# A change to a kernel

A Trainium2 kernel in Tile. Each change is traced through the code before it is run; then its result is given, and at the end why.

## The inputs

From the reference program:

~~~python
D_MODEL = 1024
BATCH = 1
SEQ = 1024
DEPTH = 1
D_MIX = D_MODEL
RET_WIDTH = D_MIX // 2
RET_HEADS = 4
RET_HEAD_DIM = RET_WIDTH // RET_HEADS
RET_CHUNK = 128
ROPE_BASE = 10000.0
SSM_WIDTH = D_MIX - RET_WIDTH
SSM_GROUP = 16
SSM_GROUPS = SSM_WIDTH // SSM_GROUP
SSM_STATE = 64
DT_MIN = 1e-3
DT_MAX = 1e-1
D_FF = 4 * D_MODEL
NORM_EPS = 1e-6
IN_COLS = 4 * RET_WIDTH + SSM_WIDTH
kernel_name = "hymba_retnet_s5_sandwich_block"
_first_inputs = setup_inputs
~~~

The reference program's inputs, by name, type and shape:

~~~text
x: float32 [1, 1024, 1024]
norm_mix_pre: float32 [1, 1024]
norm_mix_post: float32 [1, 1024]
w_in: float32 [1, 1024, 2560]
ret_gn_gain: float32 [1, 512]
ssm_lambda_re: float32 [1, 32, 64]
ssm_lambda_im: float32 [1, 32, 64]
ssm_log_dt: float32 [1, 32]
ssm_b_re: float32 [1, 32, 64, 16]
ssm_b_im: float32 [1, 32, 64, 16]
ssm_c_re: float32 [1, 32, 16, 64]
ssm_c_im: float32 [1, 32, 16, 64]
ssm_d: float32 [1, 512]
w_glu: float32 [1, 512, 1024]
w_out: float32 [1, 1024, 1024]
norm_mlp_pre: float32 [1, 1024]
norm_mlp_post: float32 [1, 1024]
w_ff1: float32 [1, 1024, 4096]
w_ff2: float32 [1, 4096, 1024]
~~~

## The kernel

This version passes the check below.

~~~python
import math
import bisect
import re
from contextlib import ExitStack
import numpy as np
import concourse.bacc as _bacc
import concourse.bass as bass
import concourse.tile as tile
from concourse import mybir
from concourse._compat import with_exitstack
from concourse.bass_utils import run_bass_kernel_spmd
from concourse.masks import make_identity
F32 = mybir.dt.float32
F32R = mybir.dt.float32r
I32 = mybir.dt.int32
AF = mybir.ActivationFunctionType
ALU = mybir.AluOpType
MUL, ADD, SUB = ALU.mult, ALU.add, ALU.subtract
PSUM = bass.MemoryType.PSUM
DRAM = bass.MemoryType.DRAM
P = 128
D = 1024
L = 1024
KB = D // P
T = 8
NCH = L // P
H = 4
G = 32
GC = 16
FB = 32
EPS = 1e-6
BUFS = {"x": 8, "rawwu": 8, "rawwqkg": 3, "rawwva": 3, "rawwvb": 3, "rawwglu": 3, "rawwo": 3,
        "raww": 4, "msq": 4, "xr": 4}
NSMALL = 1336
MAGIC = 12582912.0
LOG_GAMMA = tuple(
    float.fromhex(v)
    for v in ("-0x1.0415d8p-5", "-0x1.98ea76p-7", "-0x1.4355dcp-8", "-0x1.004016p-9")
)
@with_exitstack
def hybrid_block_kernel(ctx, tc, x, gain, wu, wv, wqkg, wglu, wout, wff1, wff2, lam, bc, dsk,
                        rope, dmask, xi, zeta, sgn, edge, out):
    nc = tc.nc
    V, S, GP, TE = nc.vector, nc.scalar, nc.gpsimd, nc.tensor
    cp = ctx.enter_context(tc.tile_pool(name="cp", bufs=1))
    u2 = ctx.enter_context(tc.tile_pool(name="u2"))
    dr = ctx.enter_context(tc.tile_pool(name="dr", bufs=1, space=DRAM))
    pa = ctx.enter_context(tc.tile_pool(name="pa", bufs=4, space=PSUM))
    pm = ctx.enter_context(tc.tile_pool(name="pm", bufs=3, space=PSUM))
    pt = ctx.enter_context(tc.tile_pool(name="pt", bufs=1, space=PSUM))
    def half(name, dt=F32, shape=(P, 512)):
        tag = re.sub("[0-9_]+", "", name)
        return u2.tile(list(shape), dt, tag=tag, name=name, bufs=BUFS.get(tag))
    def acc_ps(name, shape=(P, 512)):
        return pa.tile(list(shape), F32, tag="acc", name=name)
    def mi_ps(name, shape=(P, 512)):
        return pm.tile(list(shape), F32, tag="mi", name=name)
    small = cp.tile([P, NSMALL], F32, tag="small", name="small")
    used = [0]
    def st_ps(name):
        return pt.tile([P, 512], F32, tag="st", name=name)
    def const(name, shape, dt=F32):
        n = int(np.prod(shape[1:]))
        n8 = -(-n // 8) * 8
        o = used[0]
        used[0] += n8
        assert used[0] <= NSMALL, used[0]
        r = small[0:shape[0], o:o + n]
        if dt != F32:
            r = r.bitcast(dt)
        if len(shape) == 3:
            r = r.rearrange("p (a b) -> p a b", b=shape[2])
        return r
    rings = {}
    def ring(tag, shape, bufs):
        if tag not in rings:
            rings[tag] = [[const(f"{tag}{i}", shape) for i in range(bufs)], 0]
        r = rings[tag]
        r[1] += 1
        return r[0][r[1] % bufs]
    clock, marks, stat, last = [0.0], [], [None], [None]
    gate_info = mybir.DependencyInfo(mybir.DependencyClass.NoSync, mybir.DependencyReason.SCHED_ONLY)
    def mm(out_, lhsT, rhs, cost, **kw):
        r = TE.matmul(out_, lhsT, rhs, **kw)
        if stat[0] is not None:
            tc.add_manual_dep(r.ins, stat[0].ins.name, gate_info, reason="in order")
            stat[0] = None
        marks.append((clock[0], r.ins))
        clock[0] += cost
        return r
    def load(dst, src, lead=None):
        r = nc.sync.dma_start(dst, src)
        if lead is not None:
            i = bisect.bisect_right(marks, clock[0] - lead, key=lambda m: m[0]) - 1
            if i >= 0:
                tc.add_manual_dep(r.ins, marks[i][1].name, gate_info, reason="load no earlier")
    def split(hi, lo, src, scale=None):
        if scale is None:
            S.activation(hi, src, AF.Copy)
            V.tensor_tensor(lo, src, hi.bitcast(F32), op=SUB)
        else:
            S.activation(hi, src, AF.Copy, scale=scale)
            V.scalar_tensor_tensor(lo, src, scale, hi.bitcast(F32), op0=MUL, op1=SUB)
    def split_new(name, src, scale=None, shape=(P, 512)):
        hi, lo = half("hi_" + name, F32R, shape), half("lo_" + name, F32R, shape)
        split(hi, lo, src, scale)
        return hi, lo
    def mm3(ps, a, b, first, last):
        (ah, al), (bh, bl) = a, b
        c = 0.216 * ps.free_size() / 512
        mm(ps, ah, bh, c, start=first, stop=False)
        mm(ps, ah, bl, c, start=False, stop=False)
        mm(ps, al, bh, c, start=False, stop=last)
    hs = [slice(0, 512), slice(512, 1024)]
    def wload(name, src, lead=22.0):
        r = []
        for i in range(2):
            raw = half(f"raw_{name}_{i}")
            load(raw, src[:, hs[i]], lead)
            r.append(split_new(f"{name}_{i}", raw))
        return r
    def wblk(w, k):
        o = (k % 4) * P
        return tuple(z[:, o:o + P] for z in w[k // 4])
    gains = const("gains", [P, 36])
    load(gains, gain)
    g_pre, g_post = gains[:, 0:8], gains[:, 8:16]
    g_mpre, g_mpost = gains[:, 16:24], gains[:, 24:32]
    ones2 = const("ones2", [P, 2])
    V.memset(ones2, 1.0)
    mhalf = const("mhalf", [P, 8])
    V.memset(mhalf, -0.5)
    ident = const("ident", [P, P])
    make_identity(nc, ident)
    hT, wus, xacc = [], [], [half("xacc0"), half("xacc1")]
    def x_half(k, hf):
        xr = half(f"x_{k}{hf}")
        load(xr, x[k][:, hs[hf]])
        r = split_new(f"h{k}{hf}", xr, g_pre[:, k:k + 1])
        if k == 0:
            S.activation(xacc[hf], xr, AF.Square)
        else:
            S.activation(xr, xr, AF.Square)
            GP.tensor_tensor(xacc[hf], xacc[hf], xr, op=ADD)
        return r
    for k in range(KB):
        h0 = x_half(k, 0)
        if k % 2 == 0:
            wus += wload(f"wu{k}", wu[k // 2])
        hT.append([h0])
    for k in range(KB):
        hT[k].append(x_half(k, 1))
    lm = const("lm", [P, 3, G])
    load(lm, lam)
    sg_ = const("sgn_t", [P, 2])
    load(sg_, sgn)
    s_pm, s_mp = sg_[:, 0:1], sg_[:, 1:2]
    ed = const("ed", [GC, GC])
    load(ed, edge)
    dk = const("dk", [GC, G])
    load(dk, dsk)
    bcs = [half(f"bc{i}", shape=(P, G, GC)) for i in range(4)]
    for i in range(4):
        load(bcs[i], bc[:, i])
    a_b, b_b, a_c, b_c = bcs
    def rstd(name, sums, n):
        t = ring("rt", (P, 4), 3)[:, 0:n]
        V.tensor_scalar(t, sums, 1.0 / D, EPS, op0=MUL, op1=ADD)
        r = ring("rr", (P, 4), 4)[:, 0:n]
        GP.tensor_tensor(r, t, mhalf[:, 0:n], op=ALU.pow)
        return r
    def in_place(gen):
        n, last[0] = len(marks), None
        next(gen, None)
        stat[0] = last[0]
        if stat[0] is not None:
            tc.add_manual_dep(stat[0].ins, marks[n - 1][1].name, gate_info, reason="in order")
    def norm_sums(name, parts, n, bank=st_ps):
        ps = bank(f"ns_{name}")
        for i, a in enumerate(parts):
            for j in range(n):
                last[0] = TE.matmul(ps[:, 2 * j:2 * j + 2], a[:, j * P:(j + 1) * P], ones2,
                                    start=(i + j == 0), stop=(i == len(parts) - 1 and j == n - 1))
        return rstd(name, ps[:, 0:2 * n].rearrange("p (j two) -> p j two", two=2)[:, :, 0], n)
    def norm_bcast(name, r, n, bank=st_ps):
        pb = bank(f"nb_{name}")
        for j in range(n):
            last[0] = TE.matmul(pb[:, j * P:(j + 1) * P], r[:, j:j + 1].to_broadcast([P, P]), ident,
                                start=True, stop=True)
        return pb[:, 0:n * P]
    ud = dr.tile([T, 512, P], F32, name="ud")
    yd = dr.tile([T, GC, G, P], F32, name="yd")
    xs = dr.tile([KB, P, L], F32, name="xs")
    R, rv = [], []
    for hf in range(2):
        n64 = slice(hf * 64, hf * 64 + 64)
        pss = [acc_ps(f"u_{hf}_{b}") for b in range(4)]
        for k in range(KB):
            for b in range(4):
                mm3(pss[b], tuple(z[:, b * P:(b + 1) * P] for z in wus[k]), hT[k][hf],
                    k == 0, k == KB - 1)
        us = [half(f"us_{hf}{b}") for b in range(4)]
        for b in range(4):
            S.activation(us[b], pss[b], AF.Copy)
        rr = norm_sums(f"x{hf}", [xacc[hf]], 4)
        rv.append(rr)
        R.append(half(f"R{hf}"))
        S.activation(R[hf], norm_bcast(f"x{hf}", rr, 4), AF.Copy)
        for b in range(4):
            uT = half(f"uT_{hf}{b}", shape=(P, T, 64))
            V.tensor_tensor(uT.rearrange("p t n -> p n t"), us[b].rearrange("p (n t) -> p n t", t=T),
                            R[hf].rearrange("p (n t) -> p n t", t=T), op=MUL)
            load(ud[:, b * P:(b + 1) * P, n64].rearrange("t c n -> c t n"), uT)
    def sm(name, shape=(P, G), dt=F32):
        return const(name, shape, dt)
    def ts(o, a, s1, op0, s2=None, op1=None):
        if op1 is None:
            V.tensor_scalar(o, a, s1, None, op0=op0)
        else:
            V.tensor_scalar(o, a, s1, s2, op0=op0, op1=op1)
    def tt(o, a, b, op):
        V.tensor_tensor(o, a, b, op=op)
    def stt(o, a, s, b, op0, op1):
        V.scalar_tensor_tensor(o, a, s, b, op0=op0, op1=op1)
    def horner(q, v, cs):
        ts(q, v, cs[0], MUL)
        for c in cs[1:]:
            stt(q, q, c, v, ADD, MUL)
    def cmul(e1, e2, o_r, o_i, ar, ai, br, bi, tr, ti):
        e1.tensor_tensor(o_r, ar, br, op=MUL)
        e1.tensor_tensor(tr, ai, bi, op=MUL)
        e1.tensor_tensor(o_r, o_r, tr, op=SUB)
        e2.tensor_tensor(o_i, ar, bi, op=MUL)
        e2.tensor_tensor(ti, ai, br, op=MUL)
        e2.tensor_tensor(o_i, o_i, ti, op=ADD)
    t0, t1, t2 = sm("t0"), sm("t1"), sm("t2")
    dt_, q = sm("dt"), sm("q")
    ts(t0, lm[:, 2], -150.0, ALU.max, 100.0, ALU.min)
    ts(t1, t0, 1.0 / math.log(2.0), MUL, MAGIC, ADD)
    ts(t1, t1, MAGIC, SUB)
    ln2_hi = 0.693359375
    stt(t0, t1, -ln2_hi, t0, MUL, ADD)
    stt(t0, t1, ln2_hi - math.log(2.0), t0, MUL, ADD)
    horner(q, t0, [1.0 / math.factorial(i) for i in range(8, 0, -1)])
    ts(t1, t1, 127.0, ADD, 0.0, ALU.max)
    ts(t1, t1, 255.0, ALU.min, 8388608.0, MUL)
    ti = sm("ti", dt=I32)
    V.tensor_copy(ti, t1)
    stt(dt_, q, 1.0, ti.bitcast(F32), ADD, MUL)
    lre, e, an = sm("lre"), sm("e"), sm("an")
    ts(lre, lm[:, 0], -1e-4, ALU.min)
    lim = lm[:, 1]
    tt(t0, lre, dt_, MUL)
    ts(t0, t0, -100.0, ALU.max, 1.0 / 256.0, MUL)
    horner(e, t0, [1.0 / math.factorial(i) for i in range(7, 0, -1)])
    for _ in range(8):
        stt(e, e, 2.0, e, ADD, MUL)
    tt(an, lim, dt_, MUL)
    ts(t1, an, 1.0 / (2.0 * math.pi), MUL, MAGIC, ADD)
    ts(t1, t1, MAGIC, SUB)
    rest = 2.0 * math.pi
    for bits in (6, 14, 22):
        part = round(rest * 2.0 ** bits) / 2.0 ** bits
        stt(an, t1, -part, an, MUL, ADD)
        rest -= part
    stt(an, t1, -rest, an, MUL, ADD)
    ts(an, an, 0.25, MUL)
    tt(t0, an, an, MUL)
    sn, cm = sm("sn"), sm("cm")
    horner(q, t0, [1.0 / 362880, -1.0 / 5040, 1.0 / 120, -1.0 / 6])
    stt(sn, q, 1.0, an, ADD, MUL)
    horner(cm, t0, [-1.0 / 3628800, 1.0 / 40320, -1.0 / 720, 1.0 / 24, -0.5])
    def double_angle():
        stt(t1, cm, 1.0, sn, ADD, MUL)
        stt(cm, sn, -2.0, sn, MUL, MUL)
        ts(sn, t1, 2.0, MUL)
    double_angle()
    double_angle()
    pw, qw, vw, t8 = (half(n, shape=(P, 2, T, G)) for n in ("pw", "qw", "vw", "t8"))
    pr, pi = pw[:, 0], pw[:, 1]
    qr, qi, vr, vi = qw[:, 0], qw[:, 1], vw[:, 0], vw[:, 1]
    lb_r, lb_i = sm("lbr"), pi[:, 0]
    stt(t0, e, 1.0, cm, ADD, MUL)
    tt(lb_r, t0, e, ADD)
    stt(lb_i, e, 1.0, sn, ADD, MUL)
    ts(pr[:, 0], lb_r, 1.0, ADD)
    kr, ki = qr[:, 0], qi[:, 0]
    tt(t0, lre, lre, MUL)
    tt(t1, lim, lim, MUL)
    tt(t0, t0, t1, ADD)
    V.reciprocal(t0, t0)
    tt(t1, lb_r, lre, MUL)
    tt(t2, lb_i, lim, MUL)
    tt(t1, t1, t2, ADD)
    tt(kr, t1, t0, MUL)
    tt(t1, lb_i, lre, MUL)
    tt(t2, lb_r, lim, MUL)
    tt(t1, t1, t2, SUB)
    tt(ki, t1, t0, MUL)
    def double_up(r, i, j, w, n):
        sh = [P, n, G]
        cmul(V, V, r[:, w:w + n], i[:, w:w + n], r[:, 0:n], i[:, 0:n],
             r[:, w - 1:w].to_broadcast(sh), i[:, w - 1:w].to_broadcast(sh),
             t8[:, 0, 0:n], t8[:, 1, 0:n])
    for w in (1, 2, 4):
        double_up(pr, pi, 1, w, w)
    sh7 = [P, T - 1, G]
    cmul(V, V, qr[:, 1:T], qi[:, 1:T], pr[:, 0:T - 1], pi[:, 0:T - 1],
         qr[:, 0:1].to_broadcast(sh7), qi[:, 0:1].to_broadcast(sh7),
         t8[:, 0, 0:T - 1], t8[:, 1, 0:T - 1])
    ts(qi, qi, s_mp, MUL)
    ts(vr, pr, s_pm, MUL)
    ts(vi, pi, -1.0, MUL)
    for _ in range(3):
        stt(e, e, 2.0, e, ADD, MUL)
        double_angle()
    rho = sm("rho")
    ts(rho, e, 1.0, ADD)
    fa_r, fa_i = half("fa_r", shape=(P, 16, G)), half("fa_i", shape=(P, 16, G))
    fb = half("fb", shape=(P, 2, T, G))
    ts(t0, cm, 1.0, ADD)
    tt(t1, t0, t0, MUL)
    tt(t2, sn, sn, MUL)
    tt(t1, t1, t2, ADD)
    ts(t1, t1, -0.5, MUL, 1.5, ADD)
    tt(fa_r[:, 0], t0, t1, MUL)
    tt(t0, sn, t1, MUL)
    ts(fa_i[:, 0], t0, s_mp, MUL)
    for w in (1, 2, 4, 8):
        double_up(fa_r, fa_i, 1, w, w)
    fbr, fbi = fb[:, 0], fb[:, 1]
    V.memset(fbr[:, 0], 1.0)
    V.memset(fbi[:, 0], 0.0)
    V.tensor_copy(fbr[:, 1], fa_r[:, 15])
    V.tensor_copy(fbi[:, 1], fa_i[:, 15])
    for w, n in ((1, 1), (2, 2), (4, 2)):
        double_up(fbr[:, 1:], fbi[:, 1:], 1, w, n)
    double_up(fbr[:, 1:], fbi[:, 1:], 1, 6, 1)
    cs = half("cs", shape=(P, G, GC))
    ts(cs, a_c, s_pm, MUL)
    de = half("de", shape=(P, G, GC))
    GP.tensor_tensor(de[0:GC], dk.unsqueeze(2).to_broadcast([GC, G, GC]),
                     ed.unsqueeze(1).to_broadcast([GC, G, GC]), op=MUL)
    s3 = (P, 4, P)
    s4 = (P, 4, T, GC)
    def ssm_part(ei):
        g0 = ei * 4
        gs = slice(g0, g0 + 4)
        UT = half(f"UT{ei}", shape=s3)
        for m in range(T):
            load(UT[m * GC:(m + 1) * GC],
                 ud[T - 1 - m, ei * 64:(ei + 1) * 64, :].rearrange("(g c) n -> c g n", c=GC))
        def outer(dst, a, lr, b, li, nm):
            tmp = half(f"tmp{nm}{ei}", shape=s4)
            def bx(m):
                return m[:, gs].unsqueeze(2).to_broadcast(list(s4))
            def by(m):
                return m[:, :, gs].rearrange("p m g -> p g m").unsqueeze(3).to_broadcast(list(s4))
            V.tensor_tensor(dst, bx(a), by(lr), op=MUL)
            GP.tensor_tensor(tmp, bx(b), by(li), op=MUL)
            V.tensor_tensor(dst, dst, tmp, op=ADD)
        W = half(f"W{ei}", shape=s4)
        outer(W, a_b, qr, b_b, qi, "w")
        kt = ring("kt", (P, 4, GC), 2)
        kps = mi_ps(f"kps{ei}", (P, 4, GC))
        for g in range(4):
            TE.matmul(kps[:, g], W[:, g], cs[:, g0 + g], start=True, stop=True)
        S.activation(kt, kps, AF.Copy)
        V.tensor_tensor(kt[0:GC], kt[0:GC], de[0:GC, gs], op=ADD)
        MR = half(f"MR{ei}", shape=(P, T, 4, GC))
        GP.memset(MR, 0.0)
        for t in range(T):
            r0 = (T - 1 - t) * GC
            load(MR[r0:P, t], kt[0:P - r0])
        WT = half(f"WT{ei}", shape=s3)
        wps = mi_ps(f"wps{ei}", s3)
        for g in range(4):
            TE.transpose(wps[:, g], W[:, g].rearrange("p m c -> p (m c)"), ident)
        S.activation(WT, wps, AF.Copy)
        VV = half(f"VV{ei}", shape=s4)
        outer(VV, a_c, vr, b_c, vi, "v")
        yield
        Fr, Fi = half(f"Fr{ei}", shape=s3), half(f"Fi{ei}", shape=s3)
        A, B = half(f"A{ei}", shape=s3), half(f"B{ei}", shape=s3)
        shf = [P, 4, T, 16]
        def lowp(m):
            return m[:, :, gs].rearrange("p a g -> p g a").unsqueeze(2).to_broadcast(shf)
        def highp(m):
            return m[:, :, gs].rearrange("p a g -> p g a").unsqueeze(3).to_broadcast(shf)
        def v4(m):
            return m.rearrange("p g (b a) -> p g b a", a=16)
        cmul(V, GP, v4(Fr), v4(Fi), lowp(fa_r), lowp(fa_i), highp(fbr), highp(fbi), v4(A), v4(B))
        xps = mi_ps(f"xps{ei}", s3)
        for g in range(4):
            TE.matmul(xps[:, g], WT[:, g], UT[:, g], start=True, stop=True)
        V.tensor_tensor(A, xps, Fr, op=MUL)
        V.tensor_tensor(B[0:64], xps[64:128], Fi[64:128], op=MUL)
        V.tensor_tensor(B[64:128], xps[0:64], Fi[0:64], op=MUL)
        GP.tensor_tensor(A, A, B, op=ADD)
        yield
        for g in range(4):
            V.tensor_tensor_scan(B[:, g], rho[:, g0 + g:g0 + g + 1].to_broadcast([P, P]),
                                 A[:, g], 0.0, op0=MUL, op1=ADD)
        n1 = P - 1
        GP.tensor_tensor(A[:, :, 0:n1], B[:, :, 0:n1], Fr[:, :, 0:n1], op=MUL)
        C = half(f"C{ei}", shape=s3)
        V.tensor_tensor(C[0:64, :, 0:n1], B[64:128, :, 0:n1], Fi[64:128, :, 0:n1], op=MUL)
        V.tensor_tensor(C[64:128, :, 0:n1], B[0:64, :, 0:n1], Fi[0:64, :, 0:n1], op=MUL)
        SS = half(f"SS{ei}", shape=s3)
        V.memset(SS[:, :, 0], 0.0)
        V.tensor_tensor(SS[:, :, 1:P], A[:, :, 0:n1], C[:, :, 0:n1], op=SUB)
        MT = half(f"MT{ei}", shape=s4)
        S.activation(MT.rearrange("p g t c -> p t g c"), MR, AF.Copy)
        yps = mi_ps(f"yps{ei}", s3)
        for g in range(4):
            TE.matmul(yps[:, g], MT[:, g], UT[:, g], start=True, stop=False)
            TE.matmul(yps[:, g], VV[:, g], SS[:, g], start=False, stop=True)
        Y = half(f"Y{ei}", shape=s3)
        S.activation(Y, yps, AF.Gelu_apprx_tanh)
        load(yd[:, :, gs, :].rearrange("t c g n -> (t c) g n"), Y)
        yield
    def ssm():
        for ei in range(8):
            yield from ssm_part(ei)
    side = ssm()
    def step(n=1):
        for _ in range(n):
            next(side, None)
    vh = [None] * H
    def v_pair(pr_):
        w = wload(f"wva{pr_}", wv[2 * pr_]) + wload(f"wvb{pr_}", wv[2 * pr_ + 1])
        for h in (2 * pr_, 2 * pr_ + 1):
            vh[h] = [half(f"v_{h}{hf}", shape=s3) for hf in range(2)]
        for c in range(NCH):
            ps = acc_ps(f"v_{pr_}{c}")[:, 0:256]
            o = (c % 4) * P
            for k in range(KB):
                f = (k % 2) * 256
                mm3(ps, tuple(z[:, o:o + P] for z in hT[k][c // 4]),
                    tuple(z[:, f:f + 256] for z in w[k // 2]), k == 0, k == KB - 1)
            for i in range(2):
                S.activation(vh[2 * pr_ + i][c // 4][:, c % 4], ps[:, i * P:(i + 1) * P], AF.Copy,
                             scale=rv[c // 4][:, c % 4:c % 4 + 1])
    tabs = []
    for i in range(2):
        pair = []
        for hf in range(2):
            t = half(f"rope{i}{hf}")
            load(t, rope[:, i, hs[hf]], 20.0)
            GP.tensor_tensor(t, t, R[hf], op=MUL)
            pair.append(t)
        tabs.append(pair)
    dm, xis = half("dm", shape=(P, H, P)), half("xis", shape=(P, H, P))
    load(dm, dmask, 10.0)
    load(xis, xi, 10.0)
    zet = const("zet", [P, H])
    load(zet, zeta)
    hgain = const("hgain", [P, H])
    V.tensor_scalar(hgain, gains[:, 32:36], 0.5, None, op0=MUL)
    def proj(name, w, hf):
        ps = acc_ps(name)
        for k in range(KB):
            mm3(ps, wblk(w, k), hT[k][hf], k == 0, k == KB - 1)
        return ps
    def head_half(h, hh, qh, kh, sgt, Rs, gam):
        nm = f"{h}{hh}"
        q_, k_, v_ = qh[hh], kh[hh], vh[h][hh]
        stp = mi_ps(f"st{nm}", s3)
        for i in range(4):
            TE.matmul(stp[:, i], k_[:, i], q_[:, i], start=True, stop=True)
        smk = half(f"sm{nm}", shape=s3)
        V.tensor_tensor(smk, stp, dm[:, h].unsqueeze(1).to_broadcast(list(s3)), op=MUL)
        ktp = mi_ps(f"ktp{nm}", s3)
        kz = half(f"kz{nm}", shape=s3)
        for i in range(4):
            TE.transpose(ktp[:, i], k_[:, i], ident)
        S.activation(kz, ktp, AF.Copy, scale=zet[:, h:h + 1])
        sps = mi_ps(f"sps{nm}", s3)
        n_s = 4 - hh
        for i in range(n_s):
            TE.matmul(sps[:, i], kz[:, i], v_[:, i], start=True, stop=True)
        for i in range(n_s):
            c = hh * 4 + i
            if c == 0:
                S.activation(Rs[0][:, 0], sps[:, 0], AF.Copy)
            else:
                V.scalar_tensor_tensor(Rs[c // 4][:, c % 4], Rs[(c - 1) // 4][:, (c - 1) % 4], gam,
                                       sps[:, i], op0=MUL, op1=ADD)
        GP.tensor_tensor(q_, q_, xis[:, h].unsqueeze(1).to_broadcast(list(s3)), op=MUL)
        yield
        yps = mi_ps(f"y{nm}", s3)
        bst, mv = ring("bst", (P, 4, 6), 3), ring("mv", (P, 4, 2), 3)
        for i in range(4):
            c = hh * 4 + i
            TE.matmul(yps[:, i], smk[:, i], v_[:, i], start=True, stop=(c == 0))
            if c > 0:
                TE.matmul(yps[:, i], q_[:, i], Rs[(c - 1) // 4][:, (c - 1) % 4], start=False, stop=True)
        for i in range(4):
            V.bn_stats(bst[:, i], yps[:, i])
            V.bn_aggr(mv[:, i], bst[:, i])
        rs, nmr = ring("rs", (P, 4), 3), ring("nmr", (P, 4), 3)
        V.tensor_scalar(rs, mv[:, :, 1], EPS, None, op0=ADD)
        GP.tensor_tensor(rs, rs, mhalf[:, 0:4], op=ALU.pow)
        V.scalar_tensor_tensor(nmr, mv[:, :, 0], -1.0, rs, op0=MUL, op1=MUL)
        yn = half(f"yn{nm}", shape=s3)
        for i in range(4):
            S.activation(yn[:, i], yps[:, i], AF.Identity, bias=nmr[:, i:i + 1], scale=rs[:, i:i + 1])
        yield
        ytp = mi_ps(f"yt{nm}")
        for i in range(4):
            TE.transpose(ytp[:, i * P:(i + 1) * P], yn[:, i], ident)
        V.tensor_tensor(sgt[hh], ytp, sgt[hh], op=MUL)
        yield
    yret = [None] * H
    queue, flight = [], []
    qkv = {}
    def tick():
        step(1)
        pstep(1)
    def gate_unit(h, w):
        sgt = []
        for hf in range(2):
            tick()
            ps = proj(f"pg{h}{hf}", w, hf)
            a, b = half(f"ga{h}{hf}"), half(f"gb{h}{hf}")
            V.tensor_tensor(a, ps, R[hf], op=MUL)
            S.activation(b, a, AF.Tanh, scale=0.5)
            V.scalar_tensor_tensor(a, b, 1.0, a, op0=ADD, op1=MUL)
            sgt.append(a)
        yret[h] = sgt
    def qk_unit(h, j, w):
        pair = []
        for hf in range(2):
            nm = f"{h}{j}{hf}"
            tick()
            ps = proj(f"pj{nm}", w, hf)
            a, b = half(f"ra{nm}", shape=s3), half(f"rb{nm}")
            af = a.rearrange("p c i -> p (c i)")
            V.tensor_tensor(af, ps, tabs[0][hf], op=MUL)
            V.tensor_tensor(b[0:64], ps[64:128], tabs[1][hf][64:128], op=MUL)
            V.tensor_tensor(b[64:128], ps[0:64], tabs[1][hf][0:64], op=MUL)
            GP.tensor_tensor(af, af, b, op=ADD)
            pair.append(a)
        qkv[h, j] = pair
    def retain(h):
        Rs = [half(f"Rs{h}{hf}", shape=s3) for hf in range(2)]
        gam = float(np.exp(np.float64(np.float32(P) * np.float32(LOG_GAMMA[h]))))
        for hh in range(2):
            queue.append(head_half(h, hh, qkv[h, 0], qkv[h, 1], yret[h], Rs, gam))
    def pstep(n=1):
        for _ in range(n):
            if queue:
                flight.append(queue.pop(0))
            for g in reversed(list(flight)):
                if next(g, "end") == "end":
                    flight.remove(g)
    units = [(gate_unit, h, 3 * h + 2) for h in range(H)]
    units += [(qk_unit, h, 3 * h + j) for h in range(H) for j in range(2)]
    wn = wload(f"wqkg{units[0][2]}", wqkg[units[0][2]])
    for i, (fn, h, wi) in enumerate(units):
        w = wn
        if i + 1 < len(units):
            wn = wload(f"wqkg{units[i + 1][2]}", wqkg[units[i + 1][2]])
        if fn is gate_unit:
            gate_unit(h, w)
        else:
            qk_unit(h, wi % 3, w)
        if i == 7:
            v_pair(0)
            retain(0)
            retain(1)
    step(100)
    v_pair(1)
    retain(2)
    retain(3)
    ysp = []
    for qd in range(4):
        pair = []
        for hf in range(2):
            t = half(f"ysT{qd}{hf}", shape=(P, T, 64))
            for g in range(8):
                load(t[g * GC:(g + 1) * GC],
                     yd[:, :, qd * 8 + g, hf * 64:hf * 64 + 64].rearrange("t c n -> c t n"))
            pair.append(split_new(f"s{qd}{hf}", t.rearrange("p t n -> p n t"), None, (P, 64, T)))
        ysp.append([tuple(z.rearrange("p n t -> p (n t)") for z in a) for a in pair])
    ymix, wos = [None] * KB, []
    for j in range(4):
        w = wload(f"wglu{j}", wglu[j])
        gl = []
        for hf in range(2):
            pstep(1)
            pab = []
            for ab in range(2):
                ps = acc_ps(f"gl{j}{hf}{ab}")
                for k in range(4):
                    mm3(ps, wblk(w, ab * 4 + k), ysp[k][hf], k == 0, k == 3)
                pab.append(ps)
            th = half(f"gth{j}{hf}")
            S.activation(th, pab[1], AF.Tanh, scale=0.5)
            V.scalar_tensor_tensor(th, th, 1.0, pab[0], op0=ADD, op1=MUL)
            gl.append(split_new(f"g{j}{hf}", th, 0.5))
        ymix[4 + j] = gl
        for b in (2 * j, 2 * j + 1):
            wos.append(wload(f"wo{b}", wout[b]))
    pstep(20)
    for b in range(H):
        ymix[b] = [split_new(f"r{b}{hf}", yret[b][hf], hgain[:, b:b + 1]) for hf in range(2)]
    h2 = [[], []]
    R2 = [half("R2_0"), half("R2_1")]
    def mix_half(hf):
        sqa, mx = None, []
        for b in range(KB):
            ps = acc_ps(f"mx{hf}{b}")
            for k in range(KB):
                mm3(ps, wblk(wos[b], k), ymix[k][hf], k == 0, k == KB - 1)
            m = half(f"mxs{hf}{b}")
            S.activation(m, ps, AF.Copy, scale=g_post[:, b:b + 1])
            mx.append(m)
            sq = half(f"msq{hf}{b}")
            S.activation(sq, ps, AF.Square)
            if sqa is None:
                sqa = sq
            elif b < KB - 1:
                GP.tensor_tensor(sqa, sqa, sq, op=ADD)
            yield
        rb = half(f"rb_m{hf}")
        S.activation(rb, norm_bcast(f"m{hf}", norm_sums(f"m{hf}", [sqa, sq], 4), 4), AF.Copy)
        acc = None
        for b in range(KB):
            xr = half(f"xr{hf}{b}")
            load(xr, x[b][:, hs[hf]], 10.0)
            m = mx[b]
            (GP if b % 4 == 3 else V).tensor_tensor(m, m, rb, op=MUL)
            V.tensor_tensor(xr, m, xr, op=ADD)
            load(xs[b][:, hs[hf]], xr)
            h2[hf].append(split_new(f"h2_{hf}{b}", xr, g_mpre[:, b:b + 1]))
            S.activation(xr, xr, AF.Square)
            if acc is None:
                acc = xr
            else:
                GP.tensor_tensor(acc, acc, xr, op=ADD)
            if b % 2 == 1:
                yield
        S.activation(R2[hf], norm_bcast(f"h{hf}", norm_sums(f"h{hf}", [acc], 4), 4), AF.Copy)
        yield
    m0, m1 = mix_half(0), mix_half(1)
    for _ in range(KB):
        next(m0)
    next(m1)
    next(m1)
    for _ in range(KB - 2):
        next(m0, None)
        next(m1)
    for _ in m0:
        pass
    for _ in m1:
        pass
    CB = 2
    NC = FB // CB
    macc = [[half(f"macc{hf}{b}") for b in range(KB)] for hf in range(2)]
    w1s, w2s, acts = {}, {}, {}
    def ff1(c, hf):
        if c not in w1s:
            w1s[c] = [wload(f"w1_{f}", wff1[f]) for f in range(c * CB, (c + 1) * CB)]
        for i in range(CB):
            for _ in range(2):
                if c + 2 >= NC and hf == 1 and ending:
                    next(ending[0][0], None)
            f = c * CB + i
            ps = mi_ps(f"f1_{f}{hf}")
            for k in range(KB):
                mm3(ps, wblk(w1s[c][i], k), h2[hf][k], k == 0, k == KB - 1)
            rl = half(f"rl{f}{hf}")
            V.scalar_tensor_tensor(rl, ps, 0.0, R2[hf], op0=ALU.max, op1=MUL)
            hi, lo = half(f"ah{f}{hf}", F32R), half(f"al{f}{hf}", F32R)
            S.activation(hi, rl, AF.Square)
            GP.tensor_tensor(rl, rl, rl, op=MUL)
            V.tensor_tensor(lo, rl, hi.bitcast(F32), op=SUB)
            acts[(f, hf)] = (hi, lo)
    ending = []
    def pump(b):
        if ending and b in ending[0][1]:
            in_place(ending[0][0])
    def ff2(c, hf, parts=((0, 512),), n=1):
        for cc in range(c, c + n):
            if cc not in w2s:
                w2s[cc] = [wload(f"w2_{f}", wff2[f]) for f in range(cc * CB, (cc + 1) * CB)]
        for a0, a1 in parts:
            sl = slice(a0, a1)
            for b in range(KB):
                pump(b)
                ps = acc_ps(f"f2_{c}{hf}{b}_{a0}")[:, 0:a1 - a0]
                for i in range(n * CB):
                    mm3(ps, wblk(w2s[c + i // CB][i % CB], b),
                        tuple(z[:, sl] for z in acts[(c * CB + i, hf)]), i == 0, i == n * CB - 1)
                m = macc[hf][b][:, sl]
                if c == 0:
                    S.activation(m, ps, AF.Copy)
                else:
                    V.tensor_tensor(m, m, ps, op=ADD)
            if c + n == NC:
                while ending:
                    if next(ending[0][0], "end") == "end":
                        ending.pop(0)
                at = (0, 2, 4, 5, 6, 7) if hf == 0 else (0, 1, 2, 3, 4, 5)
                ending.append((final(hf, sl), at))
    def final(hf, sl):
        w = sl.stop - sl.start
        n = w // P
        last = hf == 1 and sl.stop == 512
        o = slice(hf * 512 + sl.start, hf * 512 + sl.stop)
        nb = 512 // w
        acc, sqs, xrs = None, [], []
        for b in range(0, KB, nb):
            xr = half(f"x1_{hf}{b}_{sl.start}", shape=(P, nb, w))
            load(xr, xs[b:b + nb, :, o].rearrange("b p c -> p b c"), 15.0)
            xrs.append(xr)
        for b in range(KB):
            sq = half(f"fsq{hf}{b}_{sl.start}")[:, 0:w]
            S.activation(sq, macc[hf][b][:, sl], AF.Square)
            if 0 < b < KB - (2 if last else 1):
                (V if hf == 1 else GP).tensor_tensor(sqs[0], sqs[0], sq, op=ADD)
            else:
                sqs.append(sq)
        yield
        nm = f"f{hf}_{sl.start}"
        r = norm_sums(nm, sqs, n, mi_ps)
        yield
        pb = norm_bcast(nm, r, n, mi_ps)
        rb = half(f"rb_{nm}")[:, 0:w]
        S.activation(rb, pb, AF.Copy)
        yield
        for b in range(KB):
            m = macc[hf][b][:, sl]
            g = g_mpost[:, b:b + 1]
            xr = xrs[b // nb][:, b % nb]
            if b in (1, 3, 5):
                S.activation(m, m, AF.Copy, scale=g)
                GP.tensor_tensor(m, m, rb, op=MUL)
                GP.tensor_tensor(xr, xr, m, op=ADD)
            else:
                V.scalar_tensor_tensor(m, m, g, pb, op0=MUL, op1=MUL)
                V.tensor_tensor(xr, xr, m, op=ADD)
            if b % nb == nb - 1:
                b0 = b - nb + 1
                q = nc.scalar if last and b % 4 == 3 else nc.sync
                q.dma_start(out[b0:b + 1, :, o].rearrange("b p c -> p b c"), xrs[b // nb])
            if b % 2 == 1:
                yield
    for item in ((ff1, 0, 0), (ff1, 1, 0), (ff2, 0, 0), (ff1, 0, 1), (ff1, 1, 1), (ff2, 0, 1)):
        item[0](*item[1:])
    for c in range(1, NC - 3):
        ff1(c + 1, 0)
        ff1(c + 1, 1)
        ff2(c, 0)
        ff2(c, 1)
    w, y, z = NC - 3, NC - 2, NC - 1
    for item in ((ff1, y, 0), (ff2, w, 0), (ff1, z, 0), (ff2, w, 1), (ff2, y, 0, ((0, 512),), 2),
                 (ff1, y, 1), (ff1, z, 1), (ff2, y, 1, ((0, 256), (256, 512)), 2)):
        item[0](*item[1:])
    for _ in ending[0][0]:
        pass
def _constants():
    j = np.arange(L)
    pos = j.astype(np.float32)
    inv = (10000.0 ** (-np.arange(64) / 64.0)).astype(np.float32)
    ang = (pos[None, :] * inv[:, None]).astype(np.float32).astype(np.float64)
    cos, sin = np.cos(ang), np.sin(ang)
    rope = np.stack([np.concatenate([cos, cos]), np.concatenate([sin, -sin])], axis=1)
    i = np.arange(P)
    loc = i.astype(np.float64)
    lg = np.array(LOG_GAMMA, np.float64)
    scale = 128.0 ** -0.5
    diff = loc[None, :] - loc[:, None]
    dmask = np.where(diff[:, None, :] >= 0,
                     np.exp(np.maximum(diff, 0.0)[:, None, :] * lg[None, :, None]), 0.0) * scale
    xi = np.broadcast_to(np.exp((loc + 1.0)[None, None, :] * lg[None, :, None]), (P, H, P))
    zeta = np.exp((P - 1 - loc)[:, None] * lg[None, :]) * scale
    sgn = np.ones((P, 2))
    sgn[64:, 0] = -1.0
    sgn[:64, 1] = -1.0
    return [np.ascontiguousarray(a, dtype=np.float32)
            for a in (rope, dmask, xi, zeta, sgn, np.eye(GC))]
def _arrays(x, norm_mix_pre, norm_mix_post, w_in, ret_gn_gain, ssm_lambda_re, ssm_lambda_im,
            ssm_log_dt, ssm_b_re, ssm_b_im, ssm_c_re, ssm_c_im, ssm_d, w_glu, w_out,
            norm_mlp_pre, norm_mlp_post, w_ff1, w_ff2):
    def cont(a):
        return np.ascontiguousarray(a)
    def col_blocks(w):
        r, c = w.shape
        return cont(w.reshape(r // P, P, c // P, P).transpose(2, 1, 0, 3).reshape(c // P, P, r))
    def row_pairs(w):
        return cont(w.reshape(4, 2, P, 512).transpose(0, 2, 1, 3).reshape(4, P, 1024))
    def row_quads(w):
        q = w.reshape(2, 4, P, 2, 256).transpose(3, 0, 2, 1, 4)
        return cont(q.reshape(4, P, 1024))
    def per_block(g):
        return g.reshape(-1, P).T
    xT = cont(np.asarray(x)[0].T.reshape(KB, P, L))
    gain = cont(np.concatenate([per_block(np.asarray(g)[0]) for g in (
        norm_mix_pre, norm_mix_post, norm_mlp_pre, norm_mlp_post, ret_gn_gain)], axis=1))
    w = np.asarray(w_in)[0]
    wu, wv = row_pairs(w[:, 2048:]), row_quads(w[:, 1024:1536])
    qkg = np.stack([col_blocks(w[:, o:o + 512]) for o in (0, 512, 1536)], axis=1)
    wqkg = cont(qkg.reshape(12, P, 1024))
    wg = np.asarray(w_glu)[0].reshape(4, P, 2, 4, P)
    wglu = cont(wg.transpose(3, 1, 2, 0, 4).reshape(4, P, 1024))
    wout = col_blocks(np.asarray(w_out)[0])
    wff1 = col_blocks(np.asarray(w_ff1)[0])
    wff2 = cont(np.asarray(w_ff2)[0].reshape(FB, P, D))
    def dup(a):
        return np.concatenate([a, a], axis=0)
    re, im = np.asarray(ssm_lambda_re)[0].T, np.asarray(ssm_lambda_im)[0].T
    ldt = np.broadcast_to(np.asarray(ssm_log_dt)[0][None, :], (64, G))
    lam = cont(np.stack([dup(re), dup(im), dup(ldt)], axis=1))
    br, bi = (np.asarray(b)[0].transpose(1, 0, 2) for b in (ssm_b_re, ssm_b_im))
    cr, ci = (np.asarray(c)[0].transpose(2, 0, 1) for c in (ssm_c_re, ssm_c_im))
    bc = cont(np.stack([np.concatenate(p, axis=0) for p in
                        ((br, bi), (bi, br), (cr, ci), (ci, cr))], axis=1))
    dsk = cont(np.asarray(ssm_d)[0].reshape(G, GC).T)
    return [xT, gain, wu, wv, wqkg, wglu, wout, wff1, wff2, lam, bc, dsk] + _constants()
NAMES = ("x", "gain", "wu", "wv", "wqkg", "wglu", "wout", "wff1", "wff2", "lam", "bc", "dsk",
         "rope", "dmask", "xi", "zeta", "sgn", "edge")
def kernel(x, norm_mix_pre, norm_mix_post, w_in, ret_gn_gain, ssm_lambda_re, ssm_lambda_im,
           ssm_log_dt, ssm_b_re, ssm_b_im, ssm_c_re, ssm_c_im, ssm_d, w_glu, w_out,
           norm_mlp_pre, norm_mlp_post, w_ff1, w_ff2):
    arrays = _arrays(x, norm_mix_pre, norm_mix_post, w_in, ret_gn_gain, ssm_lambda_re,
                     ssm_lambda_im, ssm_log_dt, ssm_b_re, ssm_b_im, ssm_c_re, ssm_c_im, ssm_d,
                     w_glu, w_out, norm_mlp_pre, norm_mlp_post, w_ff1, w_ff2)
    nc = _bacc.Bacc("TRN2", target_bir_lowering=False, num_devices=1)
    aps = {n: nc.dram_tensor(f"{n}_dram", a.shape, F32, kind="ExternalInput").ap()
           for n, a in zip(NAMES, arrays)}
    out = nc.dram_tensor("out_0_dram", (KB, P, L), F32, kind="ExternalOutput").ap()
    with tile.TileContext(nc, schedule_with_timeline_sim=True, auto_bufs=True) as tc:
        hybrid_block_kernel(tc, *(aps[n] for n in NAMES), out)
    nc.finalize()
    r = run_bass_kernel_spmd(nc, [{f"{n}_dram": a for n, a in zip(NAMES, arrays)}], core_ids=[0])
    o = np.asarray(r.results[0]["out_0_dram"])
    return np.ascontiguousarray(o.reshape(D, L).T[None])
~~~

## The check

Each version is built for the chip and then run in the instruction-level simulator with its race detector on. The run must end, and the outputs must be finite and agree with the reference within bounds. A version can fail by a data race, a semaphore race, a deadlock, NaN or inf, wrong values, a read of memory that it has not written, or a refusal by the build. The simulator fills memory that was never written with NaN and refuses most reads of bytes that still belong to an earlier tile. Tile gives a tile its slot at its first write; tiles of one tag take their slots in the order in which the code first writes them, while other ready work may be reordered; a deadlock over slots is found when the kernel is built. The race detector takes semaphore waits and drains, with what follows from them, as order. Queue order serves between TensorE's matmuls and transposes, except in the row-tile case below; on another engine it does not order a compute instruction's write after an earlier compute instruction's read, whatever the distance. It also counts as data races, when nothing orders them, two engines on one PSUM bank and 32-partition quadrant, reads included; two matmuls from different row tiles of one tiling mode into one bank and quadrant; and two Pool instructions in which different Q7 cores both read or both write the same 16 partitions, the cores being counted from each operand's start partition. A wait on an engine's compute instruction covers its earlier compute instructions. Most reads of SBUF or PSUM bytes last written under another tensor's name are refused, padding included.

## Change 1, to the kernel above

~~~diff
--- before.py
+++ after.py
@@ -620,11 +620,14 @@
             S.activation(sq, ps, AF.Square)
             if sqa is None:
                 sqa = sq
-            elif b < KB - 1:
+            else:
                 GP.tensor_tensor(sqa, sqa, sq, op=ADD)
             yield
+        r = norm_sums(f"m{hf}", [sqa], 4)
+        yield
         rb = half(f"rb_m{hf}")
-        S.activation(rb, norm_bcast(f"m{hf}", norm_sums(f"m{hf}", [sqa, sq], 4), 4), AF.Copy)
+        S.activation(rb, norm_bcast(f"m{hf}", r, 4), AF.Copy)
+        yield
         acc = None
         for b in range(KB):
             xr = half(f"xr{hf}{b}")
@@ -641,20 +644,16 @@
                 GP.tensor_tensor(acc, acc, xr, op=ADD)
             if b % 2 == 1:
                 yield
-        S.activation(R2[hf], norm_bcast(f"h{hf}", norm_sums(f"h{hf}", [acc], 4), 4), AF.Copy)
+        r = norm_sums(f"h{hf}", [acc], 4)
+        yield
+        S.activation(R2[hf], norm_bcast(f"h{hf}", r, 4), AF.Copy)
         yield
     m0, m1 = mix_half(0), mix_half(1)
     for _ in range(KB):
         next(m0)
-    next(m1)
-    next(m1)
-    for _ in range(KB - 2):
-        next(m0, None)
+    for _ in range(KB):
         next(m1)
-    for _ in m0:
-        pass
-    for _ in m1:
-        pass
+        in_place(m0)
     CB = 2
     NC = FB // CB
     macc = [[half(f"macc{hf}{b}") for b in range(KB)] for hf in range(2)]
@@ -662,25 +661,38 @@
     def ff1(c, hf):
         if c not in w1s:
             w1s[c] = [wload(f"w1_{f}", wff1[f]) for f in range(c * CB, (c + 1) * CB)]
+        pss = []
         for i in range(CB):
-            for _ in range(2):
-                if c + 2 >= NC and hf == 1 and ending:
-                    next(ending[0][0], None)
             f = c * CB + i
+            around("a", c, hf, i)
             ps = mi_ps(f"f1_{f}{hf}")
             for k in range(KB):
                 mm3(ps, wblk(w1s[c][i], k), h2[hf][k], k == 0, k == KB - 1)
+            pss.append(ps)
+        around("a", c, hf, CB)
+        for i in range(CB):
+            f = c * CB + i
             rl = half(f"rl{f}{hf}")
-            V.scalar_tensor_tensor(rl, ps, 0.0, R2[hf], op0=ALU.max, op1=MUL)
+            V.scalar_tensor_tensor(rl, pss[i], 0.0, R2[hf], op0=ALU.max, op1=MUL)
             hi, lo = half(f"ah{f}{hf}", F32R), half(f"al{f}{hf}", F32R)
             S.activation(hi, rl, AF.Square)
             GP.tensor_tensor(rl, rl, rl, op=MUL)
             V.tensor_tensor(lo, rl, hi.bitcast(F32), op=SUB)
             acts[(f, hf)] = (hi, lo)
     ending = []
-    def pump(b):
-        if ending and b in ending[0][1]:
-            in_place(ending[0][0])
+    def around(*place):
+        for _ in range(plan.get(place, 0)):
+            in_place(m1)
+        if place[0] == "a" and place[1] + 2 >= NC and place[2] == 1:
+            for _ in range(3):
+                for g, _ in ending:
+                    in_place(g)
+        if place[0] == "b":
+            for g, at in ending:
+                if place[-1] in at:
+                    in_place(g)
+    plan = {("a", 0, 0, 1): 1, ("a", 1, 0, 0): 1, ("a", 1, 0, 1): 1, ("b", 0, 0, 0): 1,
+            ("b", 0, 0, 2): 1, ("b", 0, 0, 4): 1, ("a", 0, 1, 1): 1, ("a", 0, 1, 2): 1}
     def ff2(c, hf, parts=((0, 512),), n=1):
         for cc in range(c, c + n):
             if cc not in w2s:
@@ -688,7 +700,7 @@
         for a0, a1 in parts:
             sl = slice(a0, a1)
             for b in range(KB):
-                pump(b)
+                around("b", c, hf, b)
                 ps = acc_ps(f"f2_{c}{hf}{b}_{a0}")[:, 0:a1 - a0]
                 for i in range(n * CB):
                     mm3(ps, wblk(w2s[c + i // CB][i % CB], b),
~~~

### Trace

1. The diff, hunk by hunk.
 - `mix_half`, first loop: `elif b < KB - 1` becomes `else`, so all seven later squares (tag `msq`, 4 slots) go into `sqa`. The sums take `[sqa]`, and a yield now stands after `norm_sums` and another after the `rb` activation.
 - `mix_half`, end: `r = norm_sums(...)`, a yield, then the `R2[hf]` activation. Bank: `st` (pool `pt`, 1 slot).
 - Driver: `m0` is advanced by `in_place` beside eight `next(m1)`; `m1` is left unfinished.
 - `ff1`: both `mi` tiles (pool `pm`, 3 slots) are filled first and read by Vector afterwards; `around("a", ...)` calls are placed between.
 - `pump` becomes `around` with `plan`; `ff2` calls `around("b", c, hf, b)`.

2. Sum of squares. At b = 0, `sqa = sq`; at b = 1..7, `GP.tensor_tensor(sqa, sqa, sq, op=ADD)`. Eight terms, each once, and the list no longer holds the last `sq`, so nothing is counted twice. In `norm_sums` with one part, j = 0 has `start=True` and j = 1..3 `start=False` on columns 2j..2j+1. The Trainium skill's PSUM page says a first-flagged matmul clears the bits of the whole bank in the written quadrants, and a later unflagged one overwrites where the bit is clear. Each pair of columns is written once, so the sums are right.

3. Yield count of `mix_half`: 8 (blocks), 9 (sums), 10 (`rb`), 11 to 14 (block pairs), 15 (sums for h), 16 (`R2`). `m0` receives eight `next` and then eight `in_place`, reaching 16: `R2[0]` is written and `h2[0]` holds eight pairs. `m1` receives eight `next`, reaching 8.

4. Is `m1` complete before it is read? The plan in execution order:
 - `ff1(0,0)`: place i = 1 gives step 9.
 - `ff1(1,0)`: i = 0 gives 10, i = 1 gives 11.
 - `ff2(0,0)`: b = 0, 2, 4 give 12, 13, 14, so `h2[1]` has eight entries.
 - `ff1(0,1)`: matmuls read `h2[1][k]` for k = 0..7, all present. i = 1 gives 15, i = 2 gives 16.
 The read `V.scalar_tensor_tensor(rl, pss[i], 0.0, R2[hf], ...)` follows `around("a", c, hf, CB)`, so `R2[1]` is written first. The margin is zero steps, but program order is what Tile tracks. The keys match: the calls build `("a", c, hf, i)` and `("b", c, hf, b)`, and each planned c occurs once.

5. Names. `around` uses `plan`, `ending`, `m1` and `in_place`. All are bound before the first `ff1` call in the item loop. The inner `_` shadows nothing needed.

6. PSUM `mi` slots, early phase. `ff1` holds ps0 and ps1, two of three. `m1` uses `st_ps`, another pool, so it takes none. The single `st` slot: the sums tile is released after `rstd` reads it, the broadcast tile after the `S.activation` to `rb` or `R2`, each within its own step. No step keeps an `st` tile across a yield.

7. PSUM `mi` slots, tail: can `final` with `mi_ps` starve `ff1`? `ff2(14,0,...,2)` appends `final(0, 0:512)`. Then in `ff1(14,1)`:
 - i = 0: three advances: squares, sums tile, broadcast `pb`. The sums tile is released by `rstd`; `pb` stays live.
 - ps0 is filled: pb + ps0 = 2.
 - i = 1: three advances, blocks 0 to 5.
 - ps1 is filled: pb + ps0 + ps1 = 3, exactly the pool.
 - i = 2: blocks 6 and 7, the last reads of `pb`, then exhaustion. Vector then reads ps0 and ps1.
 Every slot needed has a release earlier in program order, so there is no cycle. `ff1(15,1)` meets an exhausted generator: `next(gen, None)` returns and `stat[0]` is None.

8. Last `ff2`: part one, b = 0..7: `final(0)` is exhausted and harmless. At its end the `while` removes it and appends `final(1, 0:256)` with places 0 to 5. Part two advances that six times of its seven yields; the `while` finishes it, the last `final` is appended, and the closing loop drains it. Only one generator is ever in `ending` during iteration, and nothing is popped while `around` iterates. For c ≤ 13, c + 2 ≤ 15 < 16, so the "a" branch stays shut in the main loop.

9. Manual dependencies: could they close a cycle? `in_place` makes the generator's last matmul follow `marks[n - 1]`, the latest `mm` already traced, and the next `mm` follows that matmul. Both edges point forward in program order. Two `in_place` calls with no `mm` between overwrite `stat[0]` (sums, then broadcast, in step 7); the dropped edge is scheduling only, and the broadcast depends on the sums through `r`. A generator step with no static matmul sets it to None. Data order is Tile's own tracking, not these edges.

10. `r` now lives across a yield. It is in ring `rr`, 4 places. Calls in order: x0, x1, m0, h0, m1, h1, f0, f1 parts. No second `rstd` falls between a sums step and its broadcast step. The places of x0 and x1 (`rv`) are reused by m1 and h1, after `v_pair(1)` has read `rv`. Closed.

11. Fixed-slot SBUF tags. `msq` (4): during the interleave `sqa` of `m0` is live for only one block of `m1`; at most sqa0, sqa1 and a current square are needed, 3. `xr` (4): `acc` holds one from step 11 to 15, three rotate; `m0` has finished with its own before `m1` begins, easier than the two overlapping accumulators before.

12. Space. `mxs` peaks at 3 + 8 = 11 tiles of 2 KiB per partition against 10 before, at a moment when `ymix` of half 0 (32 KiB) is dead and `wos` is shrinking with `m1`. At b = 4 of `ff2(0,0)` the live set is roughly `h2` 64, `macc[0]` 16, w1 32, w2 16, acts 16, leftovers of `mxs` and `xr` about 16 KiB: below the main loop's set with both `macc` halves. How `auto_bufs` chooses its counts is not printed, so no sum is closed, but the growth is small.

13. Races. Added accesses are Pool adds on full-partition SBUF tiles with matching start partitions, so each Q7 core keeps its own 16. In `final`, Scalar and Vector both read `pb`; Tile's bank tracking serializes a same-bank pair of engines within a tensor. The `ff1` tiles are separate banks. `xs` for half 1 is stored in steps 11 to 14, long before `final(1)` loads it, on a tracked DRAM tile.

14. Weighing. No definite fault was found. The riskiest access is the `R2[1]` read in `ff1(0,1)`, closed by `("a", 0, 1, 2): 1`, which runs step 16 just before it. Next is the full `mi` pool in `ff1(14,1)`, closed by the last `pb` read at i = 2. The remaining doubt is the builder's slot choice under the new lifetimes. The forecast is a pass.

Verdict before the run: it passes the check (chance of passing: 88 in 100).

### Result

The version passed the check.

## Why change 1 passed

A near version read memory that it had not written, or went out of bounds:

~~~text
RuntimeError: Attempt to read data for sbuf tensor R2_1_3789 (id: 559) accessed memory that's potentially conflicting with
  - hi_wo7_1_3752 (line 53, id: 540)
~~~

From that version to this one:

~~~diff
--- before.py
+++ after.py
@@ -662,18 +662,17 @@
         if c not in w1s:
             w1s[c] = [wload(f"w1_{f}", wff1[f]) for f in range(c * CB, (c + 1) * CB)]
+        pss = []
         for i in range(CB):
-            for _ in range(2):
-                if c + 2 >= NC and hf == 1 and ending:
-                    next(ending[0][0], None)
-            if hf == 0 and c < 2:
-                in_place(m1)
-            if c == 0 and hf == 1:
-                in_place(m1)
             f = c * CB + i
+            around("a", c, hf, i)
             ps = mi_ps(f"f1_{f}{hf}")
             for k in range(KB):
                 mm3(ps, wblk(w1s[c][i], k), h2[hf][k], k == 0, k == KB - 1)
+            pss.append(ps)
+        around("a", c, hf, CB)
+        for i in range(CB):
+            f = c * CB + i
             rl = half(f"rl{f}{hf}")
-            V.scalar_tensor_tensor(rl, ps, 0.0, R2[hf], op0=ALU.max, op1=MUL)
+            V.scalar_tensor_tensor(rl, pss[i], 0.0, R2[hf], op0=ALU.max, op1=MUL)
             hi, lo = half(f"ah{f}{hf}", F32R), half(f"al{f}{hf}", F32R)
             S.activation(hi, rl, AF.Square)
@@ -682,7 +681,17 @@
             acts[(f, hf)] = (hi, lo)
     ending = []
-    def pump(b):
-        if ending and b in ending[0][1]:
-            in_place(ending[0][0])
+    def around(*place):
+        for _ in range(plan.get(place, 0)):
+            in_place(m1)
+        if place[0] == "a" and place[1] + 2 >= NC and place[2] == 1:
+            for _ in range(3):
+                for g, _ in ending:
+                    in_place(g)
+        if place[0] == "b":
+            for g, at in ending:
+                if place[-1] in at:
+                    in_place(g)
+    plan = {("a", 0, 0, 1): 1, ("a", 1, 0, 0): 1, ("a", 1, 0, 1): 1, ("b", 0, 0, 0): 1,
+            ("b", 0, 0, 2): 1, ("b", 0, 0, 4): 1, ("a", 0, 1, 1): 1, ("a", 0, 1, 2): 1}
     def ff2(c, hf, parts=((0, 512),), n=1):
         for cc in range(c, c + n):
@@ -692,7 +701,5 @@
             sl = slice(a0, a1)
             for b in range(KB):
-                if c == 0 and hf == 0 and b % 4 == 2:
-                    in_place(m1)
-                pump(b)
+                around("b", c, hf, b)
                 ps = acc_ps(f"f2_{c}{hf}{b}_{a0}")[:, 0:a1 - a0]
                 for i in range(n * CB):
~~~

The weak point is that `R2[1]` is written only in step 16 of `m1`, while `ff1(0,1)` reads it. `m1` stands at 8 after the driver. The plan takes it to 9 in `ff1(0,0)`, 11 in `ff1(1,0)` and 14 in `ff2(0,0)`. So `h2[1]` holds eight pairs before `ff1(0,1)` uses them. Then `("a", 0, 1, 1): 1` and `("a", 0, 1, 2): 1` give 15 and 16. The loop that reads `R2[hf]` starts only after `around("a", c, hf, CB)`, so the write precedes both reads in the traced code.

The near version also stood at 14 on entering `ff1(0,1)`: four advances from `hf == 0 and c < 2` and two from `b % 4 == 2`. Its `c == 0 and hf == 1` advance gave 15 at i = 0, and the read of `R2[1]` followed in that same trip. Step 16 came at i = 1. The message fits: a read of `R2_1` meets bytes associated with `hi_wo7_1`. It does not name the reader; likely it is that first `rl` instruction.

The deciding rule, from the check's text, is that a tile gets its slot at its first write and most reads of another tile's bytes are refused. Before the change, `for _ in m1: pass` finished `m1` before any `ff1`.

The trace in hindsight. The forecast was right. Step 4 decided it: recounted, `m1` goes 8, 9, 10, 11, 12, 13, 14, 15, 16, and the margin at `R2[1]` is indeed zero steps. Step 7's three `mi` tiles and step 10's ring places also recount correctly. One figure in step 12 is false: "At b = 4 of `ff2(0,0)` ... `macc[0]` 16"; in program order only b = 0 to 3 are written there, 8 KiB. The true set is smaller, so its conclusion is unharmed. Step 11's "easier than the two overlapping accumulators before" is also false: in the old driver the eight and six advances exhausted `m0` (13 yields) while `m1` had done only its eight blocks, so the two `xr` accumulators did not overlap in program order there either; the slot count for the new order stands. Step 12 also leaned on the unprinted `auto_bufs` choice. The pass settles for this build the open doubts over space and slots; it settles nothing about a chip, which was not run.

To carry over. When a generator's steps are spread among its consumers, count the yields up to each consumer's first read of each tile, in every loop trip, and confirm that the step which first writes the tile is traced before that read.
